# A change to a kernel

A Trainium2 kernel in raw Bass. Each change is traced through the code before it is run; then its result is given, and at the end why.

## The inputs

From the reference program:

~~~python
D_MODEL = 1024
BATCH = 1
SEQ = 256
DEPTH = 1
DEC_BATCH = 8
DEC_SEQ = 1
PAST_LEN = 1024
PAGE_SIZE = 128
N_HEADS_A = 8
HEAD_DIM_A = 64
MOBA_BLOCK = 256
MOBA_TOPK = 3
N_HEADS_B = 4
HEAD_DIM_B = 64
V_DIM_B = 2 * HEAD_DIM_B
WIDTH_A = N_HEADS_A * HEAD_DIM_A
WIDTH_B = N_HEADS_B * 2 * HEAD_DIM_B
D_IN = 3 * WIDTH_A + 3 * WIDTH_B + 2 * D_MODEL
D_FF = 2816
N_MOD = 9
Q_BLOCK = 128
RMS_EPS = 1e-6
kernel_name = "hybrid_moba_diffattn_macaron_step"
~~~

The reference program's inputs, by name, type and shape:

~~~text
x_prompt: float32 [1, 256, 1024]
x_sample: float32 [8, 1, 1024]
cache_k_moba: float32 [1, 80, 128, 8, 64]
cache_v_moba: float32 [1, 80, 128, 8, 64]
cache_k_diff: float32 [1, 80, 128, 4, 128]
cache_v_diff: float32 [1, 80, 128, 4, 128]
page_table: int32 [8, 8]
c_prompt: float32 [1, 1024]
c_sample: float32 [8, 1024]
w_ada: float32 [1, 1024, 9216]
b_ada: float32 [1, 9216]
norm_ffn1: float32 [1, 1024]
ffn1_w_gate: float32 [1, 1024, 2816]
ffn1_w_up: float32 [1, 1024, 2816]
ffn1_w_down: float32 [1, 2816, 1024]
norm_mix: float32 [1, 1024]
w_in: float32 [1, 1024, 5120]
qn_moba: float32 [1, 64]
kn_moba: float32 [1, 64]
qn_diff: float32 [1, 64]
kn_diff: float32 [1, 64]
lambda_q1: float32 [1, 64]
lambda_k1: float32 [1, 64]
lambda_q2: float32 [1, 64]
lambda_k2: float32 [1, 64]
subln_diff: float32 [1, 128]
w_branch_moba: float32 [1, 512, 1024]
w_branch_diff: float32 [1, 512, 1024]
w_out: float32 [1, 1024, 1024]
norm_ffn2: float32 [1, 1024]
ffn2_w_gate: float32 [1, 1024, 2816]
ffn2_w_up: float32 [1, 1024, 2816]
ffn2_w_down: float32 [1, 2816, 1024]
~~~

## The kernel

This version passes the check below. Parts that the changes do not touch are left out, as marked.

~~~python
from contextlib import ExitStack
import numpy as np
import concourse.bass as bass
from concourse import mybir
F32 = mybir.dt.float32
F32R = mybir.dt.float32r
I32 = mybir.dt.int32
ALU = mybir.AluOpType
ACT = mybir.ActivationFunctionType
AX = mybir.AxisListType
P = 128
D = 1024
KC = D // P
TP = 256
TS = 8
T = TP + TS
FF = 2816
FC = FF // P
NPAIR = FC // 2
# ... lines 20 to 22 left out
NPG = PAST // PAGE
NPHYS = 80
EPS = 1e-6
LAM_INIT = 0.2
# ... lines 27 to 33 stand in the diff
W_QKV, W_GATE, W_BR, W_OUT = 34, 46, 54, 58
W_FF2, W_DN2 = 62, 84
ADA_PRO = 4
def stream_plan():
    plan = []
    ada = lambda c: [("ada", c, 0), ("ada", c, 1)]
    for c in range(ADA_PRO):
# ... lines 41 to 57 stand in the diff
    for name, w in (("ident", 128), ("blockdiag", 128), ("ones", 128), ("half", 2), ("sel9", 9), ("sel8", 8), ("perm", 128),
                    ("negslope", 1), ("pageslope", 8), ("coef1", 1), ("coeflam", 1), ("rowA", 1), ("tri", 16),
                    ("dist", 384), ("distrow", 128), ("maskA", 512), ("maskB", 512)):
        CW[name] = (at, w)
        at += w
    return at
# ... lines 64 to 66 left out
def constants():
# ... lines 68 to 71 left out
    put("ident", np.eye(P))
    put("blockdiag", p[:, None] // 64 == p[None] // 64)
    put("ones", 1.0)
    put("half", np.stack([p < 64, p >= 64], 1))
# ... lines 76 to 89 left out
    d0 = np.where(k[None, :128] <= p[:, None], p[:, None] - k[None, :128], BIG)
    d1 = np.where(k[None] <= p[:, None] + 128, p[:, None] + 128 - k[None], BIG)
# ... lines 92 to 99 left out
class Chain:
    def __init__(self, eng, sem):
        self.eng, self.sem, self.base, self.n = eng, sem, 0, 0
    def link(self, ins):
        ins.then_inc(self.sem, 1)
        self.n += 1
        self.eng.wait_ge(self.sem, self.base + self.n)
    def enter(self, i, first, per):
        self.base, self.n, self.per = self.n + (i - first) * per, 0, per
        self.at = self.base
    def leave(self, before, count):
        assert self.n == self.per
        self.base, self.n = 0, before + count * self.per
def build(nc, A, O):
    ctx = ExitStack()
    with ctx:
        at = [((nc.sbuf_base + 31) // 32) * 32]
        end = nc.sbuf_usable_end
        def place(name, shape, dt=F32, where=None):
            size = int(np.prod(shape[1:])) * 4
            where = where if where is not None else at
            h = nc.alloc_sbuf_tensor_at(name, shape, dt, offset=where[0])
            where[0] = (where[0] + size + 31) // 32 * 32
            assert where[0] <= end, (name, where[0], end)
            return h
# ... lines 125 to 140 stand in the diff
        tmps = place("tmps", [P, 2, TS])
        region = at[0]
        r = [region]
        ahi = place("ahi", [P, FC, T], F32R, r)
        alo = place("alo", [P, FC, T], F32R, r)
        sil = place("sil", [P, 2, T], where=r)
        act = place("act", [P, 2, T], where=r)
        yst = place("yst", [P, 2, D], where=r)
        ysts = place("ysts", [TS, D], where=r)
        r = [region]
        xtok = place("xtok", [P, 2, D], where=r)
        xtoks = place("xtoks", [TS, D], where=r)
# ... lines 153 to 159 stand in the diff
        vtoks = place("vtoks", [TS, D], where=r)
        gT = place("gT", [P, 2 * KC, T], where=r)
        stat = place("stat", [P, 64], where=r)
        sall_at = r[0]
        sall = place("sall", [P, NPG, RW], where=r)
        area = r[0]
        qpad = [place(f"qpad{s}", [P, KC, 64], where=[sall_at + s * KC * 64 * 4]) for s in range(2)]
        r = [area]
        vT = place("vT", [P, 2, T], where=r)
        kst = place("kst", [P, 2, 256], where=r)
        ksts = place("ksts", [TS, 256], where=r)
        sqb = place("sqb", [P, 2, T], where=r)
        r = [area]
        kTs = [[place(f"kTs{a}{s}", [P, 512], where=r) for s in range(2)] for a in "AB"]
        r = [area]
        prob = place("prob", [P, PAST], where=r)
        b0 = place("b0", [P, P], where=r)
        ecur = place("ecur", [P, P], where=r)
        dcur = place("dcur", [TS, RW], where=r)
        plog = [place(f"plog{h}", [P, 384], where=r) for h in range(2)]
        pts_at = r[0]
        r = [area]
        om = place("om", [P, 2, 512], where=r)
        r = [pts_at]
        pts = [place(f"pts{h}", [P, 384], where=r) for h in range(2)]
        ncur = place("ncur", [P, 1], where=r)
        ev0 = place("ev0", [P, P], where=r)
        r = [area]
        osq = place("osq", [P, 4, T], where=r)
        bank = ctx.enter_context(nc.psum_tensor("bank", [P, 8, 512], F32))
        def C(name, lo=0, hi=None):
            a, w = CW[name]
            return const[:, a + lo:a + (w if hi is None else hi)]
        ident = C("ident")
        s_raw = [sem(f"raw_landed{s}") for s in range(SLOTS)]
        s_rows, s_crow, s_x, s_const = sem("rows_landed"), sem("crow_landed"), sem("x_landed"), sem("const_landed")
        s_hi, s_lo, s_gemm = sem("hi_ready"), sem("lo_ready"), sem("gemm_done")
# ... lines 197 to 208 left out
        s_turn, s_tok, s_rowout = sem("kv_turned"), sem("kv_tokens_ready"), sem("kv_rows_stored")
        s_qpad, s_kTp = sem("q_padded"), [sem(f"k_turned{a}") for a in "AB"]
        s_kv = [[sem(f"kv_landed{a}{s}") for s in range(KVS)] for a in "AB"]
        s_kTs, s_kS = [sem(f"k_turned_ready{a}") for a in "AB"], [sem(f"k_scored{a}") for a in "AB"]
        s_ncur = sem("own_scores_ready")
        s_sig, s_sigend = sem("gate_out"), sem("last_gates_ready")
        s_ecur, s_cur = sem("current_products"), sem("current_scores")
# ... lines 216 to 218 left out
        s_pv, s_pvd, s_om, s_ext = sem("v_used"), sem("sample_out"), sem("sample_masked"), sem("sample_extracted")
# ... lines 220 to 232 left out
        def ff_block(w, i):
            return km(w)[:, :, bass.ds(i * 256, 256)]
        def fixed_block(n):
            for first, w in ((W_DN1, down_w[0]), (W_DN2, down_w[1])):
                if first <= n < first + 12:
                    cb, third = divmod(n - first, 3)
                    k1 = min(FC, 8 * third + 8)
                    return km(w)[:, 8 * third:k1, cb * 256:cb * 256 + 256], k1 - 8 * third, 256
            if W_QKV <= n < W_BR:
                c = (n - W_QKV) * 256
                return km(A["w_in"])[:, :, c:c + 256], KC, 256
            if W_BR <= n < W_OUT:
                w = A["w_branch_diff"] if n >= W_BR + 2 else A["w_branch_moba"]
                c = (n - W_BR) % 2 * 512
                return km(w)[:, :, c:c + 512], 4, 512
            c = (n - W_OUT) * 256
            return km(A["w_out"])[:, :, c:c + 256], KC, 256
        def half_view(tensor, key, t):
            n = key[1]
            nk, w = (KC, 256) if W_FF1 <= n < W_DN1 or W_FF2 <= n < W_DN2 else fixed_block(n)[1:]
            return tensor[:, 0:nk * w].rearrange("p (k n) -> p k n", k=nk)[:, :, t * w // 2:(t + 1) * w // 2]
        def half_done(n, t):
# ... lines 255 to 270 stand in the diff
                eng.wait_ge(s_pv, 2 * (prev - 16) + ab + 1)
            load_half(eng, ab, (CACHE_K if use < 16 else CACHE_V)[ab], s, half, use)
        def chunk_of(ab, g):
            return (g + 2 * ab) % 4
        def turned_chunk(eng, ab, s, g, copy):
            eng.wait_ge(s_kTp[ab], NPG * s + g + 1)
            if NPG * s + g >= 2:
                eng.wait_ge(s_kS[ab], NPG * s + g - 1)
            copy(kTs[ab][g % 2][:, :], bank[:, 2 + 2 * (g % 2) + ab, :]).then_inc(s_kTs[ab], 1)
        def gate(eng, s, func):
            eng.wait_ge(s_gemm, half_done(W_GATE + s, 1))
            b = 2 if s == 7 else 0
            nc.scalar.activation(gT[:, 2 * s:2 * s + 2, :], bank[:, b:b + 2, 0:T], func).then_inc(s_sig, 1)
# ... lines 284 to 292 stand in the diff
                    sp.wait_ge(s_lo, half_done(prev[1], 1) + 2 * shift)
            def load_ada(c, half, key, shift=0):
                slot_free(key, shift)
                src = A["w_ada"][0].rearrange("(k p) n -> p k n", p=P)[:, 4 * half:4 * half + 4, bass.ds(c * 512, 512)]
                s = slot_of(key)
                sp.dma_start(raw[s][:, :].rearrange("p (k n) -> p k n", k=4), src).then_inc(s_raw[s], 16)
            def load_w(n):
                src, nk, w = fixed_block(n)
                slot_free(("w", n))
                s = slot_of(("w", n))
                sp.dma_start(raw[s][:, 0:nk * w].rearrange("p (k n) -> p k n", k=nk), src).then_inc(s_raw[s], 16)
            def load_ff(w, i, key, shift=0):
                slot_free(key, shift)
                s = slot_of(key)
                sp.dma_start(raw[s][:, :].rearrange("p (k n) -> p k n", k=KC), ff_block(w, i)).then_inc(s_raw[s], 16)
            for c in range(ADA_PRO):
                for half in range(2):
                    load_ada(c, half, ("ada", c, half))
            def ff1_step(i, first, rate):
                d = i - first if rate else 0
                load_ff(gate_w[0], i, ("w", W_FF1 + 2 * first), 2 * d)
                load_ada(ADA_PRO + i, 0, ("ada", ADA_PRO + first, 0), d)
                load_ada(ADA_PRO + i, 1, ("ada", ADA_PRO + first, 1), d)
                load_ff(up_w[0], i, ("w", W_FF1 + 2 * first + 1), 2 * d)
# ... lines 317 to 348 stand in the diff
                load_ff(up_w[1], i, ("w", W_FF2 + 2 * key_pair + 1), 2 * d)
            ff2_pair(0, 0, 0)
            ff2_pair(1, 1, 0)
            with sp.Fori(1, NPAIR // 2) as i:
                ff2_pair(2 * i, 2, 2 * (i - 1))
                ff2_pair(2 * i + 1, 3, 2 * (i - 1))
            ff2_pair(NPAIR - 1, NPAIR - 1, 0)
            for u in range(12):
                load_w(W_DN2 + u)
            for cb in range(4):
                sp.wait_ge(s_ys, 2 * (cb + 1))
                sp.dma_start(O["y_prompt"][0].rearrange("(a p) d -> p a d", p=P)[:, :, cb * 256:cb * 256 + 256],
                             yst[:, :, cb * 256:cb * 256 + 256]).then_inc(s_yout, 16)
                sp.dma_start(O["y_sample"][:, 0, cb * 256:cb * 256 + 256], ysts[:, cb * 256:cb * 256 + 256]).then_inc(s_yout, 16)
            sp.wait_ge(s_yout, 16 * 8)
            sp.wait_ge(s_rowout, 16 * 16)
        @block.gpsimd
# ... lines 366 to 372 stand in the diff
                ab, kind, p = u // 6, u % 6 // 2, u % 2
                if kind == 0:
                    continue
                turned += 1
                pool.wait_ge(s_tok, 2 * turned)
                c0 = 256 * p
                name = ("k", "v")[kind - 1] + ("_moba", "_diff")[ab]
                dst = O[name + "_prompt"][0, 0].rearrange("(a p) h d -> p a (h d)", p=P)[:, :, c0:c0 + 256]
                dsts = O[name + "_sample"][0, :, 0].rearrange("s h d -> s (h d)")[:, c0:c0 + 256]
                f0 = 512 * ab + c0
                src = kst[:, :, :] if kind == 1 else vtok[:, :, f0:f0 + 256]
# ... lines 384 to 390 stand in the diff
            a.dma_start(rows[:, :], A["params"]).then_inc(s_rows, 16)
            a.dma_start(crow[:, :], A["c_rows"]).then_inc(s_crow, 16)
            a.dma_start(xtok[:, :, :], A["x_prompt"][0].rearrange("(a p) d -> p a d", p=P)).then_inc(s_x, 16)
            a.dma_start(xtoks[:, :], A["x_sample"][:, 0, :]).then_inc(s_x, 16)
            def hi(n, t, key=None, d=0):
                key = key or ("w", n)
                s = slot_of(key)
                a.wait_ge(s_raw[s], landed(key) + 16 * d)
                if not (isinstance(n, int) and n < 2):
                    recut = isinstance(n, int) and n in (W_BR, W_BR + 1, W_OUT, W_OUT + 1)
                    a.wait_ge(s_gemm, half_done(n, 1 if recut else t) - 4)
                nc.scalar.activation(half_view(whi[key[1] % 2], key, t), half_view(raw[s], key, t), ACT.Copy).then_inc(s_hi, 1)
            def ada_row(c):
                a.wait_ge(s_ada, c + 1)
                if not (isinstance(c, int) and c == 0):
                    a.wait_ge(s_sel, c)
                nc.scalar.activation(adarow[:, :], bank[:, 4, :], ACT.Copy).then_inc(s_adarow, 1)
            def squares(cb, ready, count):
                a.wait_ge(ready, count)
                nc.scalar.activation(work[:, 2 * cb:2 * cb + 2, :], x[:, 2 * cb:2 * cb + 2, :], ACT.Square).then_inc(s_sq, 1)
            def root(ap, ready, count, done):
                a.wait_ge(ready, count)
# ... lines 413 to 418 left out
            def silu(i, base, pairs):
                a.wait_ge(s_gemm, half_done(base + 2 * i, 1))
# ... lines 421 to 423 left out
            def act_hi(i, pairs):
                a.wait_ge(s_act, pairs + i + 1)
                nc.scalar.activation(ahi[:, bass.ds(2 * i, 2), :], act[:, :, :], ACT.Copy).then_inc(s_ahi, 1)
            def ff_turn(i, base, pairs, key_i, d, ada):
# ... lines 428 to 430 left out
                if ada:
                    ada_row(ADA_PRO + i)
# ... lines 433 to 443 left out
            for c in range(ADA_PRO):
                ada_row(c)
# ... lines 446 to 452 left out
            with a.Fori(1, NPAIR - 1) as i:
                ff_turn(i, W_FF1, 0, 1, i - 1, True)
            ff_turn(NPAIR - 1, W_FF1, 0, NPAIR - 1, 0, True)
            def y_out(cb):
                a.wait_ge(s_yT, cb + 1)
                nc.scalar.activation(yst[:, :, cb * 256:cb * 256 + 256], bank[:, 4, :].rearrange("p (a n) -> p a n", a=2), ACT.Copy).then_inc(s_ys, 1)
# ... lines 459 to 466 stand in the diff
                        squares((m - 11) // 6, s_xup, (m - 11) // 6 + 1)
                    hi(first + m // 2, m % 2)
# ... lines 469 to 475 stand in the diff
                n = W_QKV + u
                ab, kind, p = u // 6, u % 6 // 2, u % 2
                hi(n + 1, 1)
# ... lines 479 to 486 stand in the diff
                src = bank[:, b:b + 2, 0:T]
                if kind < 2:
                    dst = (qT, kT)[kind]
# ... lines 490 to 498 left out
                if kind > 0:
                    toks += 1
            for s in range(TS):
# ... lines 502 to 508 left out
                if s < 6:
                    hi(W_GATE + s + 1, 1)
                    hi(W_GATE + s + 2, 0)
                if s == 6:
                    hi(W_GATE + 7, 1)
            hi(W_BR, 0)
            hi(W_BR, 1)
            gate(a, 6, ACT.Copy)
            hi(W_BR + 1, 0)
            hi(W_BR + 1, 1)
# ... lines 519 to 530 left out
            nc.scalar.activation(sall[:, :, 0:P], bank[:, 6:8, :].rearrange("p a (g r) -> p (a g) r", g=4), ACT.Copy).then_inc(s_pTs, 1)
            a.wait_ge(s_dps, 1)
            nc.scalar.activation(dcur[:, 0:P], bank[0:TS, 3, 0:P], ACT.Copy).then_inc(s_dcur, 1)
# ... lines 534 to 554 left out
            for m in range(4, 10):
                hi(W_BR + m // 2, m % 2)
            a.wait_ge(s_mix, 1)
            nc.scalar.activation(ahi[:, 0:4, :], gT[:, 0:4, :], ACT.Copy).then_inc(s_ahi, 1)
            hi(W_OUT + 1, 0)
            hi(W_OUT + 1, 1)
            a.wait_ge(s_mix, 2)
            nc.scalar.activation(ahi[:, 4:8, :], gT[:, 4:8, :], ACT.Copy).then_inc(s_ahi, 1)
            for m in range(4, 11):
                if m in (6, 8, 10):
                    squares((m - 6) // 2, s_xup, 5 + (m - 6) // 2)
                hi(W_OUT + m // 2, m % 2)
# ... lines 567 to 570 left out
            with a.Fori(0, NPAIR // 2) as i:
                ff_turn(2 * i, W_FF2, NPAIR, 0, i, False)
                ff_turn(2 * i + 1, W_FF2, NPAIR, 1, i, False)
            ff_turn(NPAIR - 1, W_FF2, NPAIR, NPAIR - 1, 0, False)
            down(W_DN2, False)
# ... lines 576 to 578 left out
        def _(v):
            ch = Chain(v, s_vch)
            dve = nc.vector
            def lo(n, t, key=None, d=0):
                key = key or ("w", n)
                s = slot_of(key)
                v.wait_ge(s_raw[s], landed(key) + 16 * d)
                v.wait_ge(s_hi, half_done(n, t))
                dve.tensor_tensor(half_view(wlo[key[1] % 2], key, t), half_view(raw[s], key, t), half_view(whi[key[1] % 2], key, t).bitcast(F32),
                                  ALU.subtract).then_inc(s_lo, 1)
            def mod_add(c):
                v.wait_ge(s_sel, c + 1)
                b = par[:, bass.ds(R_BADA + 4 * c, 4)].unsqueeze(2).broadcast_to([P, 4, 9])
                dve.tensor_tensor(mod[:, bass.ds(4 * c, 4), :], bank[:, 5, 0:36].rearrange("p (t m) -> p t m", t=4), b, ALU.add).then_inc(s_mod, 1)
# ... lines 593 to 600 left out
            def norm_rows(t):
# ... lines 602 to 604 left out
                ch.link(dve.tensor_tensor(ws, x[:, :, TP:T], rstd[:, 0:1, TP:T].broadcast_to([P, KC, TS]), ALU.mult))
# ... lines 606 to 620 left out
            def act_mul(i, base, pairs):
                v.wait_ge(s_sil, pairs + i + 1)
                v.wait_ge(s_gemm, half_done(base + 2 * i + 1, 1))
                dve.tensor_tensor(act[:, :, :], sil[:, :, :], bank[:, 2:4, 0:T], ALU.mult).then_inc(s_act, 1)
            def act_lo(i, ahis):
                v.wait_ge(s_ahi, ahis + i + 1)
                dve.tensor_tensor(alo[:, bass.ds(2 * i, 2), :], act[:, :, :], ahi[:, bass.ds(2 * i, 2), :].bitcast(F32), ALU.subtract).then_inc(s_alo, 1)
            def ff_turn(i, base, pairs, ahis, key_i, d, ada):
# ... lines 629 to 635 left out
                if ada:
                    mod_add(ADA_PRO + i)
# ... lines 638 to 656 left out
            dve.tensor_scalar(misc[:, 2:4], C("half"), misc[:, 0:1], None, ALU.mult).then_inc(s_par, 1)
# ... lines 658 to 670 left out
            for c in range(ADA_PRO):
                mod_add(c)
            v.wait_ge(s_mod, ADA_PRO)
# ... lines 674 to 679 left out
            with v.Fori(1, NPAIR - 1) as i:
                ff_turn(i, W_FF1, 0, 0, 1, i - 1, True)
            ff_turn(NPAIR - 1, W_FF1, 0, 0, NPAIR - 1, 0, True)
            def down(first, gate, ada):
                for m in range(3, 27 if ada else 24):
                    if ada and m == 4:
                        v.wait_ge(s_mod, 6)
                        ch.link(dve.tensor_scalar(mod[:, 2 * KC:3 * KC, :], mod[:, 2 * KC:3 * KC, :], 0.5, None, ALU.mult))
                        v.wait_ge(s_mod, 10)
                        coefficients(1, R_N2)
                    if m in (10, 16, 22):
# ... lines 691 to 705 stand in the diff
                if nk > 1:
                    v.wait_ge(s_qk, nk - 1)
                ch.link(dve.tensor_scalar(rstd[:, :, :], bank[:, 6:8, 0:T], 1.0 / 64, EPS, ALU.mult, ALU.add))
                dve.reciprocal(rstd[:, :, :], rstd[:, :, :]).then_inc(s_nvar, 1)
            def head_norm(u):
                ab, kind, p = u // 6, u % 6 // 2, u % 2
                v.wait_ge(s_nrstd, nk)
                dst = (qT, kT)[kind][:, 4 * ab + 2 * p:4 * ab + 2 * p + 2, :]
                g = 8 + 2 * kind + ab
                dve.scalar_tensor_tensor(out=dst, in0=dst, scalar=misc[:, g:g + 1], in1=rstd[:, :, :], op0=ALU.mult, op1=ALU.mult).then_inc(s_qk, 1)
            def tokens(u):
                ab, kind, p = u // 6, u % 6 // 2, u % 2
                v.wait_ge(s_turn, tk)
                f0 = 512 * ab + 256 * p
                if kind == 1 and tk > 1:
                    v.wait_ge(s_rowout, 32 * (tk - 1))
                dst = kst[:, :, :] if kind == 1 else vtok[:, :, f0:f0 + 256]
                dsts = ksts[:, :] if kind == 1 else vtoks[:, f0:f0 + 256]
                dve.tensor_copy(dst, bank[:, 4, :].rearrange("p (a n) -> p a n", a=2)).then_inc(s_tok, 1)
                dve.tensor_copy(dsts, bank[0:TS, 5, 0:256]).then_inc(s_tok, 1)
            for u in range(13):
                if u < 12:
                    lo(W_QKV + u + 1, 1)
                w = (u - 1) % 6 // 2
# ... lines 730 to 747 stand in the diff
            ch.link(ins)
            def pad_q(s):
                if s >= 2:
                    for ab in range(2):
                        v.wait_ge(s_kS[ab], NPG * (s - 1))
                for h in range(2):
                    ins = dve.tensor_scalar(qpad[s % 2][:, :, 30 + h], qT[:, :, TP + s], C("half", h, h + 1), None, ALU.mult)
# ... lines 755 to 760 left out
            for ab in range(2):
                for h in range(2):
                    ins = dve.tensor_scalar(ev0[:, :].rearrange("p (m s a h) -> p m s a h", m=4, s=TS, a=2)[:, :, :, ab, h], prod[:, 4 * ab:4 * ab + 4, :],
                                            C("half", h, h + 1), None, ALU.mult)
            ins.then_inc(s_ecur, 1)
            v.wait_ge(s_mod, ADAC)
# ... lines 767 to 771 left out
            for s in range(TS):
                for g in range(NPG):
                    turned_chunk(v, 1, s, g, dve.tensor_copy)
                    if g == 2 and 1 <= s < TS - 1:
                        pad_q(s + 1)
                if s < 6:
                    lo(W_GATE + s + 1, 1)
                    lo(W_GATE + s + 2, 0)
                if s == 6:
                    lo(W_GATE + 7, 1)
            for ab in range(2):
                v.wait_ge(s_kS[ab], NPG * TS)
# ... lines 784 to 806 left out
            lo(W_BR, 0)
            lo(W_BR, 1)
# ... lines 809 to 816 left out
            dve.memset(sall[:, :, P:RW], 0.0).then_inc(s_diag, 1)
            lo(W_BR + 1, 0)
            lo(W_BR + 1, 1)
# ... lines 820 to 831 left out
            for c in range(KC):
                for h in range(2):
# ... lines 834 to 840 left out
                    for seg, (e0, e1) in enumerate(((0, 128), (128, 384))):
# ... lines 842 to 855 left out
            v.wait_ge(s_ext, TS)
# ... lines 857 to 868 left out
            for q in range(4):
                ab, half = q // 2, q % 2
# ... lines 871 to 873 left out
                v.wait_ge(s_gemm, half_done(W_BR + q, 1))
                if q == 0:
                    v.wait_ge(s_sig, TS)
# ... lines 877 to 886 left out
            for half in range(2):
                v.wait_ge(s_ahi, NPAIR + half + 1)
                v.wait_ge(s_mix, half + 1)
                dve.tensor_tensor(alo[:, 4 * half:4 * half + 4, :], gT[:, 4 * half:4 * half + 4, :], ahi[:, 4 * half:4 * half + 4, :].bitcast(F32),
                                  ALU.subtract).then_inc(s_alo, 1)
            for m in range(2, 11):
                if m in (6, 8, 10):
                    cb = (m - 6) // 2
                    v.wait_ge(s_gemm, half_done(W_OUT + cb, 1))
                    x_update(2 * (cb % 2), 2 * cb, 5)
                lo(W_OUT + m // 2, m % 2)
            v.wait_ge(s_gemm, half_done(W_OUT + 3, 1))
# ... lines 899 to 901 left out
            with v.Fori(0, NPAIR // 2) as i:
                ff_turn(2 * i, W_FF2, NPAIR, NPAIR + 2, 0, i, False)
                ff_turn(2 * i + 1, W_FF2, NPAIR, NPAIR + 2, 1, i, False)
            ff_turn(NPAIR - 1, W_FF2, NPAIR, NPAIR + 2, NPAIR - 1, 0, False)
            down(W_DN2, 8, False)
        @block.tensor
        def _(pe):
            mm = nc.tensor.matmul
            def product(b, slot, k, w, col, xh, xl, start, stop):
# ... lines 911 to 913 left out
                mm(out, wh, xh, start=start, stop=False)
                mm(out, wh, xl, start=False, stop=False)
                return mm(out, wl, xh, start=False, stop=stop)
            def block_half(b, n, parity, half, xh, xl, nk=KC, w=256, k0=0, first=True, last=True, chunks=None):
                pe.wait_ge(s_lo, half_done(n, half))
                per = w // P // 2
                for t in range(half * per, half * per + per):
                    for k in range(nk):
                        if chunks and t == 0:
                            pe.wait_ge(chunks[0], chunks[1](k))
                        ins = product(b + t, parity, k, w, t * P, xh[:, k0 + k, :], xl[:, k0 + k, :], first and k == 0, last and k == nk - 1)
                ins.then_inc(s_gemm, 1)
            def ada(c, key_c=None, d=0):
                key_c = c if key_c is None else key_c
                if not (isinstance(c, int) and c == 0):
                    pe.wait_ge(s_adarow, c)
                for half in range(2):
                    key = ("ada", key_c, half)
                    s = slot_of(key)
                    pe.wait_ge(s_raw[s], landed(key) + 16 * d)
                    for j in range(4):
                        ins = mm(bank[32 * j:32 * j + 32, 4, :], csilu[:, 4 * half + j, :], raw[s][:, 512 * j:512 * j + 512], start=(half == 0), stop=(half == 1))
                ins.then_inc(s_ada, 1)
            def ada_turn(c):
                pe.wait_ge(s_adarow, c + 1)
                if not (isinstance(c, int) and c == 0):
                    pe.wait_ge(s_mod, c)
                for t in range(4):
                    ins = mm(bank[:, 5, 9 * t:9 * t + 9], adarow[:, P * t:P * t + P], C("sel9"), start=True, stop=True)
                ins.then_inc(s_sel, 1)
            def norm_sum(t, cb):
                pe.wait_ge(s_sq, 4 * t + cb + 1)
                for c in (2 * cb, 2 * cb + 1):
                    ins = mm(bank[:, 6, 0:T], C("ones"), work[:, c, :], start=(c == 0), stop=(c == KC - 1))
# ... lines 948 to 952 left out
            nc.tensor.transpose(bank[:, 7, 0:NROWS], rows[:, :], ident[0:NROWS, 0:NROWS])
            nc.tensor.transpose(bank[:, 6, 0:72], crow[:, :], ident[0:72, 0:72]).then_inc(s_parT, 1)
            pe.wait_ge(s_x, 32)
            for r2 in range(2):
                if r2:
                    pe.wait_ge(s_xfirst, 1)
                for q in range(4):
                    c = 4 * r2 + q
                    for tt in range(2):
                        nc.tensor.transpose(bank[:, q, P * tt:P * tt + P], xtok[:, tt, P * c:P * c + P], ident)
                    ins = nc.tensor.transpose(bank[:, q, TP:T], xtoks[:, P * c:P * c + P], ident[0:TS, 0:TS])
# ... lines 964 to 966 left out
            mm(bank[:, 6, 0:2], C("ones"), misc[:, 2:4], start=True, stop=True).then_inc(s_lamsum, 1)
            pe.wait_ge(s_lamexp, 1)
            ada(0)
            for cb in range(4):
                norm_sum(0, cb)
            ada_turn(0)
            for c in range(1, ADA_PRO):
                ada(c)
                ada_turn(c)
# ... lines 976 to 985 left out
            def ff1_turn(i, key_i, d, chunks=None):
                ff_gate(i, W_FF1 + 2 * i, 0, chunks)
                ada(ADA_PRO + i, ADA_PRO + key_i, d)
                ff_up(i, W_FF1 + 2 * i + 1, 0)
                ada_turn(ADA_PRO + i)
            ff1_turn(0, 0, 0, (s_hlo, lambda k: k + 1))
            with pe.Fori(1, NPAIR) as i:
                ff1_turn(i, 1, i - 1)
            def down(first, pairs, alos, xups, with_ada):
                for cb in range(4):
                    for third in range(3):
                        n = first + 3 * cb + third
                        if cb == 0:
                            pe.wait_ge(s_alo, alos - NPAIR + (4, 8, 11)[third])
                        if third == 0:
# ... lines 1001 to 1003 left out
                                pe.wait_ge(s_act, pairs)
                            else:
                                pe.wait_ge(s_xup, xups + cb - 1)
# ... lines 1007 to 1024 stand in the diff
                pe.wait_ge(s_xup, 8 + cb + 1)
                if cb:
                    pe.wait_ge(s_ys, 2 * cb)
                for t in range(2):
                    for tt in range(2):
                        nc.tensor.transpose(bank[:, 4, 256 * tt + P * t:256 * tt + P * t + P], x[:, 2 * cb + t, P * tt:P * tt + P], ident)
                    ins = nc.tensor.transpose(bank[0:TS, 5, P * t:P * t + P], x[:, 2 * cb + t, TP:T], ident)
                ins.then_inc(s_yT, 1)
            down(W_DN1, NPAIR, NPAIR, 0, True)
            nk = tk = 0
            for u in range(13):
                n = W_QKV + u
# ... lines 1037 to 1043 left out
                kind = w % 6 // 2
                if u > 0 and kind < 2:
# ... lines 1046 to 1048 left out
                    for t in range(2):
                        ins = mm(bank[:, 6 + t, 0:T], C("blockdiag"), sqb[:, t, :], start=True, stop=True)
# ... lines 1051 to 1054 left out
                if u > 0 and kind > 0:
                    ab, p = w // 6, w % 2
                    if kind == 1:
                        pe.wait_ge(s_qk, nk)
                    else:
# ... lines 1060 to 1066 stand in the diff
                        for tt in range(2):
                            nc.tensor.transpose(bank[:, 4, 256 * tt + P * t:256 * tt + P * t + P], src[:, P * tt:P * tt + P], ident)
# ... lines 1069 to 1079 stand in the diff
                for ab in range(2):
                    use = 2 * s + g // 4
                    m = chunk_of(ab, g)
                    if g % 4 == 0:
                        pe.wait_ge(s_kv[ab][use % KVS], kv_landed(use))
                    if NPG * s + g >= 2:
# ... lines 1086 to 1092 stand in the diff
                for ab in range(2):
                    m = chunk_of(ab, g)
                    at_ = 30 - (4 * s + 2 * ab)
                    pe.wait_ge(s_kTs[ab], NPG * s + g + 1)
                    mm(bank[32 * m:32 * m + 32, 6 + g // 4, :], qpad[s % 2][:, 4 * ab + m, at_:at_ + 32], kTs[ab][g % 2][:, :],
                       start=(s == 0 and g % 4 < 2), stop=(s == TS - 1 and g % 4 >= 2)).then_inc(s_kS[ab], 1)
            def gate_block(s):
# ... lines 1100 to 1103 left out
                for t in range(2):
                    block_half(2 if s == 7 else 0, W_GATE + s, (W_GATE + s) % 2, t, hhi, hlo)
            pe.wait_ge(s_proj, 12)
            pe.wait_ge(s_tok, 16)
# ... lines 1108 to 1111 left out
            for s in range(TS):
                for g in range(0, NPG, 2):
                    for ahead in (g + 2, g + 3):
                        if ahead < NPG:
                            chunk_turn(s, ahead)
                        elif s + 1 < TS:
# ... lines 1118 to 1124 left out
            def prompt_scores(c):
                for h in range(2):
                    r0, r1 = 64 * h, 64 * h + 64
                    mm(bank[:, h, 0:128], qT[r0:r1, c, 0:128], kT[r0:r1, c, 0:128], start=True, stop=True)
                    mm(bank[:, h, 128:384], qT[r0:r1, c, 128:256], kT[r0:r1, c, 0:256], start=True, stop=True).then_inc(s_psc, 1)
# ... lines 1130 to 1132 left out
            for g in range(NPG):
                ins = mm(bank[:, 6 + g // 4, P * (g % 4):P * (g % 4) + P], prob[:, P * g:P * g + P], C("perm"), start=True, stop=True)
            ins.then_inc(s_pT, 1)
            pe.wait_ge(s_diag, 2)
            pe.wait_ge(s_sig, TS)
            mm(bank[0:TS, 3, 0:P], C("sel8"), ecur[:, :], start=True, stop=True).then_inc(s_dps, 1)
# ... lines 1139 to 1141 left out
            for c in range(KC):
                if c:
                    pe.wait_ge(s_om, c)
                for half in range(2):
                    for ab in range(2):
                        use = 16 + 2 * c + half
# ... lines 1148 to 1154 stand in the diff
                    r0 = 16 * c + 8 * ab
                    ins = mm(bank[0:32, 4 + ab, :], dcur[:, r0:r0 + 32], vtoks[:, 512 * ab:512 * ab + 512], start=False, stop=True)
                ins.then_inc(s_pvd, 1)
                for h in range(2 if c < 4 else 1):
# ... lines 1159 to 1161 left out
                    for e in range(3):
                        ins = nc.tensor.transpose(bank[:, 6 + h, P * e:P * e + P], plog[h][:, P * e:P * e + P], ident)
# ... lines 1164 to 1169 left out
                for f in range(KC):
                    ins = mm(bank[:, 3, TS * f + c:TS * f + c + 1], om[:, f // 4, P * (f % 4):P * (f % 4) + P], C("ones", 0, 1), start=True, stop=True)
# ... lines 1172 to 1175 left out
                for h in range(2 if c < 4 else 1):
# ... lines 1177 to 1179 left out
                    mm(out[:, 0:TP], vtok[:, 0, v0:v0 + wd], pts[h][:, 0:256], start=True, stop=False)
                    ins = mm(out[:, 128:TP], vtok[:, 1, v0:v0 + wd], pts[h][:, 256:384], start=False, stop=True)
                ins.then_inc(s_po, 1)
            pe.wait_ge(s_osq, 1)
            for q in range(4):
                ins = mm(bank[:, 4 + q, 0:T], C("ones"), osq[:, q, :], start=True, stop=True)
            ins.then_inc(s_osum, 1)
            for q in range(4):
                n = W_BR + q
                ab, half = q // 2, q % 2
# ... lines 1190 to 1194 left out
                for t in range(2):
                    block_half(4 * half, n, n % 2, t, hhi, hlo, nk=4, w=512, k0=4 * ab)
            for cb in range(4):
                n = W_OUT + cb
# ... lines 1199 to 1202 left out
                for t in range(2):
                    block_half(2 * (cb % 2), n, n % 2, t, ahi, alo, chunks=(s_alo, lambda k: NPAIR + 1 + k // 4) if cb == 0 else None)
# ... lines 1205 to 1208 left out
            ff_gate(0, W_FF2, NPAIR, (s_hlo, lambda k: 2 * KC + k + 1))
            ff_up(0, W_FF2 + 1, NPAIR)
            with pe.Fori(0, NPAIR // 2) as i:
                for q in range(1, 3):
                    j = 2 * i + q
                    ff_gate(j, W_FF2 + 2 * j, NPAIR)
                    ff_up(j, W_FF2 + 2 * j + 1, NPAIR)
            down(W_DN2, 2 * NPAIR, 2 * NPAIR + 2, 8, False)
OUTS = [("y_prompt", (1, TP, D)), ("y_sample", (TS, 1, D)),
        ("k_moba_prompt", (1, 1, TP, 8, 64)), ("v_moba_prompt", (1, 1, TP, 8, 64)),
        ("k_diff_prompt", (1, 1, TP, 4, 128)), ("v_diff_prompt", (1, 1, TP, 4, 128)),
        ("k_moba_sample", (1, TS, 1, 8, 64)), ("v_moba_sample", (1, TS, 1, 8, 64)),
        ("k_diff_sample", (1, TS, 1, 4, 128)), ("v_diff_sample", (1, TS, 1, 4, 128))]
# ... lines 1222 to 1224 left out
def kernel(**inputs):
# ... lines 1226 to 1237 left out
    A = {k: nc.dram_tensor(f"in_{k}", a.shape, mybir.dt.from_np(a.dtype), kind="ExternalInput").ap() for k, a in arrays.items()}
    O = {k: nc.dram_tensor(f"out_{k}", s, F32, kind="ExternalOutput").ap() for k, s in OUTS}
    build(nc, A, O)
    r = run_bass_kernel_spmd(nc, [{f"in_{k}": a for k, a in arrays.items()}], core_ids=[0])
    return tuple(r.results[0][f"out_{k}"] for k, _ in OUTS)
~~~

## The check

Each version is built for the chip and then run in the instruction-level simulator with its race detector on. The run must end, and the outputs must be finite and agree with the reference within bounds. A version can fail by a data race, a semaphore race, a deadlock, NaN or inf, wrong values, a read of memory that it has not written, or a refusal by the build. The simulator fills memory that was never written with NaN and refuses most reads of bytes that still belong to an earlier tile. The race detector takes semaphore waits and drains, with what follows from them, as order. Queue order serves between TensorE's matmuls and transposes, except in the row-tile case below; on another engine it does not order a compute instruction's write after an earlier compute instruction's read, whatever the distance. It also counts as data races, when nothing orders them, two engines on one PSUM bank and 32-partition quadrant, reads included; two matmuls from different row tiles of one tiling mode into one bank and quadrant; and two Pool instructions in which different Q7 cores both read or both write the same 16 partitions, the cores being counted from each operand's start partition. A wait on an engine's compute instruction covers its earlier compute instructions. Most reads of SBUF or PSUM bytes last written under another tensor's name are refused, padding included.

## Change 1, to the kernel above

~~~diff
--- before.py
+++ after.py
@@ -27,7 +27,7 @@
 UNIT = 2048
 SLOTS = 4
 ADAC = NMOD * D // 512
-KVS = 2
+KVS = 3
 RW = 152
 BIG = 1e30
 W_FF1, W_DN1 = 0, 22
@@ -41,17 +41,30 @@
         plan += ada(c)
     for i in range(NPAIR):
         plan += [("w", W_FF1 + 2 * i)] + ada(ADA_PRO + i) + [("w", W_FF1 + 2 * i + 1)]
-    for i in range(2):
-        plan += [("w", W_DN1 + 6 * i + u) for u in range(6)] + ada(ADA_PRO + NPAIR + i)
-    plan += [("w", W_QKV + u) for u in range(6)] + ada(ADAC - 1)
-    plan += [("w", n) for n in range(W_QKV + 6, W_DN2 + 12)]
+    for i in range(3):
+        plan += [("w", W_DN1 + 4 * i + u) for u in range(4)] + ada(ADA_PRO + NPAIR + i)
+    plan += [("w", n) for n in range(W_QKV, W_DN2 + 12)]
     return plan
 PLAN = stream_plan()
-POS = {key: i for i, key in enumerate(PLAN)}
+def slots():
+    where, fills, before = {}, {}, {}
+    last = [None] * SLOTS
+    age, count = list(range(-SLOTS, 0)), [0] * SLOTS
+    for i, key in enumerate(PLAN):
+        lent = key[0] == "w" and W_GATE <= key[1] < W_OUT
+        s = min(range(SLOTS - 1 if lent else SLOTS), key=lambda j: age[j])
+        age[s] = i
+        count[s] += 1
+        where[key], fills[key], before[key] = s, count[s], last[s]
+        last[s] = key
+    return where, fills, before
+WHERE, FILLS, BEFORE = slots()
+LENT = SLOTS - 1
+LENT_LAST = max(n for kind, n, *_ in PLAN if kind == "w" and n < W_GATE and WHERE[(kind, n)] == LENT)
 def slot_of(key):
-    return POS[key] % SLOTS
+    return WHERE[key]
 def landed(key):
-    return 16 * (POS[key] // SLOTS + 1)
+    return 16 * FILLS[key]
 CW = {}
 def _columns():
     at = 0
@@ -125,16 +138,19 @@
         def sem(name):
             return ctx.enter_context(nc.semaphore(name))
         const = place("const", [P, NCONST])
+        raw_at = [at[0] + 4 * UNIT * s for s in range(SLOTS)]
         raw = [place(f"raw{s}", [P, UNIT]) for s in range(SLOTS)]
         whi = [place(f"whi{s}", [P, UNIT], F32R) for s in range(2)]
         wlo = [place(f"wlo{s}", [P, UNIT], F32R) for s in range(2)]
         x = place("x", [P, KC, T])
+        hhi_at = at[0]
         hhi = place("hhi", [P, KC, T], F32R)
         hlo = place("hlo", [P, KC, T], F32R)
         mod = place("mod", [P, NMOD * KC, 9])
         par = place("par", [P, NROWS])
         adarow = place("adarow", [P, 512])
         csilu = place("csilu", [P, KC, 32])
+        work_at = at[0]
         work = place("work", [P, KC, T])
         rstd = place("rstd", [P, 2, T])
         misc = place("misc", [P, 64])
@@ -153,7 +169,9 @@
         rows = place("rows", [NROWS, P], where=r)
         crow = place("crow", [72, P], where=r)
         r = [region]
-        kv = [[place(f"kv{a}{s}", [P, 4, 512], where=r) for s in range(KVS)] for a in "AB"]
+        kv = [[place(f"kv{a}{s}", [P, 4, 512], where=r) for s in range(KVS - 1)] for a in "AB"]
+        kv_lent = [place("kvA_lent", [P, 4, 512], where=[raw_at[LENT]]), place("kvB_lentK", [P, 4, 512], where=[work_at]),
+                   place("kvB_lentV", [P, 4, 512], where=[hhi_at])]
         qT = place("qT", [P, KC, T], where=r)
         kT = place("kT", [P, KC, T], where=r)
         vtok = place("vtok", [P, 2, D], where=r)
@@ -255,16 +273,27 @@
             return 2 * n + t + 1
         CACHE_K = (A["cache_k_moba"][0].rearrange("n t h d -> n t (h d)"), A["cache_k_diff"][0].rearrange("n t h d -> n t (h d)"))
         CACHE_V = (A["cache_v_moba"][0].rearrange("n t h d -> n t (h d)"), A["cache_v_diff"][0].rearrange("n t h d -> n t (h d)"))
+        def kv_slot(ab, use):
+            if use % KVS < KVS - 1:
+                return kv[ab][use % KVS]
+            return kv_lent[0 if ab == 0 else 1 if use < 16 else 2]
         def load_half(eng, ab, cache, s, half, use):
             for q in range(4):
                 g = 4 * half + q
                 page = eng.value_load(A["page_table"][s:s + 1, g:g + 1], min_val=0, max_val=NPHYS - 1)
-                eng.dma_start(kv[ab][use % KVS][:, q, :], cache[bass.ds(page, 1)].rearrange("a t d -> (a t) d")).then_inc(s_kv[ab][use % KVS], 16)
+                eng.dma_start(kv_slot(ab, use)[:, q, :], cache[bass.ds(page, 1)].rearrange("a t d -> (a t) d")).then_inc(s_kv[ab][use % KVS], 16)
         def kv_landed(use):
             return 64 * (use // KVS + 1)
         def kv_load(eng, ab, use):
             s, half = divmod(use % 16, 2)
             prev = use - KVS
+            if use == KVS - 1:
+                if ab == 0:
+                    eng.wait_ge(s_lo, half_done(LENT_LAST, 1))
+                else:
+                    eng.wait_ge(s_ecur, 1)
+            if ab == 1 and use >= 16 and use % KVS == KVS - 1 and use - KVS < 16:
+                eng.wait_ge(s_gemm, half_done(W_GATE + 7, 1))
             if 0 <= prev < 16:
                 eng.wait_ge(s_kTs[ab], 4 * prev + 4)
             elif prev >= 16:
@@ -284,9 +313,11 @@
         @block.sync
         def _(sp):
             def slot_free(key, shift=0):
-                if POS[key] < SLOTS:
+                prev = BEFORE[key]
+                if prev is None:
                     return
-                prev = PLAN[POS[key] - SLOTS]
+                if slot_of(key) == LENT and key[0] == "w" and prev[0] == "w" and prev[1] < W_GATE <= key[1]:
+                    sp.wait_ge(s_pv, 2 * (4 * TS - 1 - (4 * TS - 1 - (KVS - 1)) % KVS - 16) + 1)
                 if prev[0] == "ada":
                     sp.wait_ge(s_ada, prev[1] + 1 + shift)
                 else:
@@ -317,32 +348,31 @@
             ff1_step(0, 0, 0)
             with sp.Fori(1, NPAIR) as i:
                 ff1_step(i, 1, 1)
-            for i in range(2):
-                for u in range(6):
-                    load_w(W_DN1 + 6 * i + u)
+            for i in range(3):
+                for u in range(4):
+                    load_w(W_DN1 + 4 * i + u)
                 c = ADA_PRO + NPAIR + i
                 for half in range(2):
                     load_ada(c, half, ("ada", c, half))
             for u in range(6):
                 load_w(W_QKV + u)
-            for half in range(2):
-                load_ada(ADAC - 1, half, ("ada", ADAC - 1, half))
             sp.wait_ge(s_gemm, half_done(W_QKV - 1, 1))
-            for use in range(KVS):
+            for use in range(KVS - 1):
                 kv_load(sp, 0, use)
             for u in range(6, 12):
                 load_w(W_QKV + u)
             for n in range(W_GATE, W_GATE + 3):
                 load_w(n)
+            kv_load(sp, 0, KVS - 1)
             for s in range(TS):
                 load_w(W_GATE + 3 + s)
                 kv_load(sp, 0, 2 * s + KVS)
                 kv_load(sp, 0, 2 * s + KVS + 1)
-            for n in range(W_BR + 3, W_BR + 6):
-                load_w(n)
             for use in range(2 * TS + KVS, 4 * TS):
                 kv_load(sp, 0, use)
-            for n in range(W_BR + 6, W_FF2):
+                if use == 2 * TS + KVS:
+                    load_w(W_BR + 3)
+            for n in range(W_OUT, W_FF2):
                 load_w(n)
             def ff2_pair(i, key_pair, d):
                 load_ff(gate_w[1], i, ("w", W_FF2 + 2 * key_pair), 2 * d)
@@ -366,7 +396,7 @@
         def _(pool):
             pool.dma_start(const[:, :], A["consts"]).then_inc(s_const, 16)
             pool.wait_ge(s_gemm, half_done(W_QKV - 1, 1))
-            for use in range(KVS):
+            for use in range(KVS - 1):
                 kv_load(pool, 1, use)
             turned = 0
             for u in range(12):
@@ -384,7 +414,7 @@
                 srcs = ksts[:, :] if kind == 1 else vtoks[:, f0:f0 + 256]
                 pool.dma_start(dst, src).then_inc(s_rowout, 16)
                 pool.dma_start(dsts, srcs).then_inc(s_rowout, 16)
-            for use in range(KVS, 4 * TS):
+            for use in range(KVS - 1, 4 * TS):
                 kv_load(pool, 1, use)
         @block.scalar
         def _(a):
@@ -459,8 +489,8 @@
                 nc.scalar.activation(ysts[:, cb * 256:cb * 256 + 256], bank[0:TS, 5, 0:256], ACT.Copy).then_inc(s_ys, 1)
             def down(first, ada):
                 for m in range(3, 27 if ada else 24):
-                    if ada and m == 17:
-                        ada_row(ADA_PRO + NPAIR)
+                    if ada and m in (12, 20):
+                        ada_row(ADA_PRO + NPAIR + (m - 12) // 8)
                     if not ada and m in (14, 20):
                         y_out((m - 14) // 6)
                     if ada and m in (11, 17, 23):
@@ -469,7 +499,7 @@
             down(W_DN1, True)
             squares(3, s_xup, 4)
             root(rstd[:, 0, :], s_var, 2, s_rstd)
-            ada_row(ADA_PRO + NPAIR + 1)
+            ada_row(ADAC - 1)
             norm_hi(1)
             nsq = toks = 0
             for u in range(12):
@@ -479,8 +509,6 @@
                 hi(n + 2, 0)
                 if u and (u - 1) % 6 < 4:
                     root(rstd[:, :, :], s_nvar, nsq, s_nrstd)
-                if u == 7:
-                    ada_row(ADAC - 1)
                 b = 2 * (u % 2)
                 c0 = 4 * ab + 2 * p
                 a.wait_ge(s_gemm, half_done(n, 1))
@@ -691,15 +719,15 @@
                         cb = (m - 10) // 6
                         v.wait_ge(s_gemm, half_done(first + 3 * cb + 2, 1))
                         x_update(2 * (cb % 2), 2 * cb, gate)
-                    if ada and m == 20:
-                        mod_add(ADA_PRO + NPAIR)
+                    if ada and m in (15, 23):
+                        mod_add(ADA_PRO + NPAIR + (m - 15) // 8)
                     lo(first + m // 2, m % 2)
                 v.wait_ge(s_gemm, half_done(first + 11, 1))
                 x_update(2, 6, gate)
             down(W_DN1, 2, True)
             variance(1)
             norm_rows(1)
-            mod_add(ADA_PRO + NPAIR + 1)
+            mod_add(ADAC - 1)
             nk = tk = 0
             def head_variance(u):
                 v.wait_ge(s_nsum, nk)
@@ -730,18 +758,13 @@
                 if u > 0 and w < 2:
                     nk += 1
                     head_variance(u - 1)
-                if u == 6:
-                    tk += 1
-                    tokens(u - 1)
                 if u < 12:
                     lo(W_QKV + u + 2, 0)
                 if u > 0 and w < 2:
                     head_norm(u - 1)
-                if u > 0 and w > 0 and u != 6:
+                if u > 0 and w > 0:
                     tk += 1
                     tokens(u - 1)
-                if u == 8:
-                    mod_add(ADAC - 1)
             v.wait_ge(s_qk, 8)
             for buf in range(2):
                 ins = dve.memset(qpad[buf][:, :, :], 0.0)
@@ -1007,18 +1030,19 @@
                         nk = min(FC - 8 * third, 8)
                         for t in range(2):
                             block_half(2 * (cb % 2), n, n % 2, t, ahi, alo, nk=nk, k0=8 * third, first=(third == 0), last=(third == 2))
-                        if with_ada and (cb, third) == (1, 2):
-                            ada(ADA_PRO + NPAIR)
-                        if with_ada and (cb, third) == (2, 1):
-                            ada_turn(ADA_PRO + NPAIR)
+                        u = 3 * cb + third
+                        if with_ada and u in (3, 7):
+                            ada(ADA_PRO + NPAIR + u // 4)
+                        if with_ada and u in (5, 9):
+                            ada_turn(ADA_PRO + NPAIR + u // 8)
                         if with_ada and cb and third == 1:
                             norm_sum(1, cb - 1)
                         if not with_ada and cb and third == 1:
                             y_turn(cb - 1)
                 if with_ada:
-                    ada(ADA_PRO + NPAIR + 1)
+                    ada(ADAC - 1)
                     norm_sum(1, 3)
-                    ada_turn(ADA_PRO + NPAIR + 1)
+                    ada_turn(ADAC - 1)
                 else:
                     y_turn(3)
             def y_turn(cb):
@@ -1060,7 +1084,7 @@
                         pe.wait_ge(s_proj, w + 1)
                     if tk:
                         pe.wait_ge(s_tok, 2 * tk)
-                    if tk == 4:
+                    else:
                         pe.wait_ge(s_mod, ADAC)
                     for t in range(2):
                         src = kT[:, 4 * ab + 2 * p + t, :] if kind == 1 else vT[:, t, :]
@@ -1069,11 +1093,6 @@
                         ins = nc.tensor.transpose(bank[0:TS, 5, P * t:P * t + P], src[:, TP:T], ident)
                     ins.then_inc(s_turn, 1)
                     tk += 1
-                if u == 6:
-                    pe.wait_ge(s_tok, 8)
-                    ada(ADAC - 1)
-                if u == 7:
-                    ada_turn(ADAC - 1)
             pe.wait_ge(s_ecur, 1)
             mm(bank[:, 7, 0:1], ev0[:, :], C("ones", 0, 1), start=True, stop=True).then_inc(s_cur, 1)
             def chunk_turn(s, g):
@@ -1086,7 +1105,7 @@
                         pe.wait_ge(s_kTs[ab], NPG * s + g - 1)
                     b = 2 + 2 * (g % 2) + ab
                     for q in range(4):
-                        ins = nc.tensor.transpose(bank[:, b, P * q:P * q + P], kv[ab][use % KVS][:, q, P * m:P * m + P], ident)
+                        ins = nc.tensor.transpose(bank[:, b, P * q:P * q + P], kv_slot(ab, use)[:, q, P * m:P * m + P], ident)
                     ins.then_inc(s_kTp[ab], 1)
             def chunk_scores(s, g):
                 pe.wait_ge(s_qpad, s + 1)
@@ -1148,7 +1167,7 @@
                         pe.wait_ge(s_kv[ab][use % KVS], kv_landed(use))
                         r0 = 16 * c + 8 * ab
                         for q in range(4):
-                            ins = mm(bank[32 * q:32 * q + 32, 4 + ab, :], sall[:, 4 * half + q, r0:r0 + 32], kv[ab][use % KVS][:, q, :],
+                            ins = mm(bank[32 * q:32 * q + 32, 4 + ab, :], sall[:, 4 * half + q, r0:r0 + 32], kv_slot(ab, use)[:, q, :],
                                      start=(half == 0), stop=(half == 1 and q > 0))
                         ins.then_inc(s_pv, 1)
                 for ab in range(2):
~~~

### Trace

1. The diff in order.
 - `KVS` 2→3: three cache slots per side, three `s_kv` semaphores per side.
 - `stream_plan`: ada chunks 15, 16, 17 each follow four down weights. Nothing of ada is left in QKV.
 - `slots()` replaces `POS % SLOTS`: raw slot 3 is skipped for weights 46..57.
 - `raw_at`, `hhi_at`, `work_at`, `kv_lent`: third slots laid over raw3, work and hhi.
 - `kv_slot`, and new waits in `kv_load`.
 - `slot_free`: extra `s_pv` wait.
 - SP and Pool load order.
 - ACT `ada_row` at m=12 and 20, then 17; DVE `mod_add` at m=15 and 23, then 17; tokens(5) moved later.
 - PE `ada` at u=3, 7 and `ada_turn` at u=5, 9, then 17; QKV ada removed; `s_mod` wait at the first turn; reads go through `kv_slot`.

2. Placement. A cache slot is 4*512*4 = 8192 bytes. raw3 is UNIT*4 = 8192 bytes. work and hhi are 8*264*4 = 8448 bytes. `raw_at` is taken after const, at a 32-byte multiple, and 8192 keeps it aligned, so it equals raw3's address. The region still holds two slots per side (`range(KVS - 1)`), so nothing grows.

3. Slot table. Ada prologue takes positions 0..7, pairs 8..51, down 52..69, w34 is at 70, w45 at 81. All are position mod 4. w34..w37 take slots 2, 3, 0, 1. Slot 3 gets w35, w39, w43, so `LENT_LAST` is 43. At w46 the ages are slot0=80, slot1=81, slot2=78, so w46, w47, w48 take 2, 0, 1, repeating to w57 in slot 1. w58 takes slot 3 (before = w43), w59 slot 2, w60 slot 0, w61 slot 1, w62 slot 3, then period four. Does the FF2 Fori still fit? One trip loads four weights, one fill per slot. `2*shift` is 8(i-1), matching eight halves, and `landed(key) + 16*d` matches one fill. It fits. FF1 trips also hold four units.

4. Down with ada on DN1. The loads are w22-25, ada15 (slots 0, 1), w26-29, ada16 (slots 2, 3), w30-33, ada17 (slots 0, 1).
 - PE u=3, after w25: `ada(15)` needs `s_adarow` 15 and slots freed by lo of w22 and w23. ACT m=12 then copies the row before `hi(28,0)`. w28's slot needs `s_ada` 16, already signalled. ACT reaches m=12 because m=11 needs only gemm of w25.
 - PE u=5, after w27: `ada_turn(15)` (5//8=0) needs `s_adarow` 16 from m=12 and `s_mod` 15. lo(27,1) is DVE m=11, ahead of `mod_add(15)` at m=15. No cycle.
 - PE u=7, after w29: `ada(16)`; lo(29,1) is DVE m=15, issued after `mod_add(15)`, whose `s_sel` 16 came at u=5. `norm_sum(1,1)` follows and needs `s_sq` 6 from ACT m=17, before ACT m=20. ACT m=17 needs `s_xup` 2 from DVE m=16, which needs gemm of w27. Closed.
 - PE u=9: `ada_turn(16)` (9//8=1) needs `s_adarow` 17 (ACT m=20) and `s_mod` 16 (DVE m=15). DVE m=23 waits for `s_sel` 17; lo(31,1) was m=19. DVE m=22 waits for gemm of w30. Closed.
 - End: `ada(17)`, `norm_sum(1,3)`, `ada_turn(17)`. ACT does squares(3), root, `ada_row(17)`; root depends on the norm sum, issued before the turn. `ada_turn(17)` needs `s_mod` 17 from m=23. DVE then adds 17. w36 and w37 wait for `s_ada` 18; `hi(36,0)` comes at QKV u=0, after `ada_row(17)`. No hang.

5. PSUM banks 4 and 5. Ada uses bank 4 and its turn bank 5. The first token transpose into both has tk=0 and waits for `s_mod` 18. That is DVE's read of bank 5, which follows `s_sel` 18, which follows `s_adarow` 18, ACT's read of bank 4. Both readers are ordered. For tk>0, `s_tok` 2*tk covers them. tokens(5) at the end of u=6 has the same shape as tokens(4) at u=5. The removed `ada_row`, `mod_add`, `ada` and `ada_turn` for 17 vanish together, and the s_mod total stays 18.

6. SP order, QKV to gates. w46 needs lo(42), w47 lo(44), w48 lo(45,1). Then use 2 goes to raw3 after `s_lo` of (43,1). `lo` waits for `s_hi` and the landed DMA, so both raw3 readers and the old write are ordered.
 - s=0: w49 (slot 2) needs lo(46,1), DVE QKV u=11; uses 3, 4 need turned chunks of uses 0, 1.
 - s=3: w52 needs lo(49,1), end of DVE s=2; uses 9, 10 replace 6, 7, read at s=3. s=4 needs uses 8 and 9: 8 was issued in trip 2 and 9 waits only for use 6.
 - s=7: w56 needs lo(53,1), issued at s=6; uses 17, 18 need `s_kTs` 60 and 64.
 - Then use 19 waits for `s_pv` 1, and w57 follows. Could PV of use 16 need w57? Its hi is in `for m in range(4, 10)`, placed after the W_BR and W_BR+1 work, and its gemm is after PE's c loop. w57's slot needs lo(54,1), issued before the loop. No cycle.

7. w58 over kvA_lent. The wait is 2*(31 - 29%3 - 16)+1 = 2*13+1 = 27. Use 29 is the last with remainder 2, and its ab=0 increment is number 2*13+0+1 = 27. The weight therefore overwrites raw3 only after PE's last read. SP issues w58 after use 31, which needs PV of use 28 only. hi(58) reads bytes newly written under raw3.

8. kv semaphores. Slot 2 receives uses 2, 5, 8, 11, 14, 17: use 17 waits for 64*(5+1)=384, the sixth group of four DMAs. Every refill waits for a consumer of the previous use (`s_kTs` or `s_pv`), so no increment of a later use can meet an earlier wait. The Trainium skill's DMA page warns about two DMAs in flight sharing one semaphore; only the full count of 64 is awaited here, and refills cannot overlap that wait.

9. kvB_lentK on work, uses 2, 5, 8, 11, 14. Pool waits for `s_ecur` 1 first, DVE's last current-token product; the earlier norm readers of work precede QKV gemms, hence `s_qk` and that increment. Pool waits after all row stores, and neither DVE nor PE needs use 2 before `s_ecur`. The printed later write is `squares` at W_OUT, behind `s_xup` 5 and PE work after the K turns. Lines 767-771 and the attention-output lines are left out; whether they touch work in the K phase cannot be read.

10. kvB_lentV on hhi, uses 17, 20, 23, 26, 29. Use 17 waits for `s_gemm` of (W_GATE+7, 1), PE's last gate read of hhi. K uses up to 15 and use 16 are already issued, and gate 7 needs no V page, so no hang. hhi is read by branch blocks after the c loop, holding attention output. Its writes stand in left-out lines. The diff sum (`s_osq`, over full T) and the wait for the sample extraction (`s_ext` TS) come after the loop, which fits a split written after use 29 is read at c=6; a split of prompt columns inside the loop would collide, and no printed line shows one.

11. Weighing. Counts, slots, banks and queue orders all close. The riskiest access is kvB_lentV on hhi: its start is closed by `eng.wait_ge(s_gemm, half_done(W_GATE + 7, 1))`, its end rests on unprinted split lines. Second is work during the K turns. No printed line yields a fault, so the forecast is a pass.

Verdict before the run: it passes the check (chance of passing: 80 in 100).

### Result

The version passed the check.

## Why change 1 passed

A near version deadlocked:

~~~text
DeadlockException: Deadlock detected!
simulate(): machine quiescent with 40 timeline(s) still parked — deadlock:
  Core 0: SP waits for PE, PE waits for SP.
  The program has branches, so an instruction said to be still to come may never run.
  Core 0: SP is stuck at I-1644 (EventSemaphore, just before kernel.py:334): v_used (Sem173) is 6 and must be >= 27. PE I-10858 (Matmult, kernel.py:1170) would add 1, b
~~~

From that version to this one:

~~~diff
--- before.py
+++ after.py
@@ -369,9 +369,9 @@
                 kv_load(sp, 0, 2 * s + KVS)
                 kv_load(sp, 0, 2 * s + KVS + 1)
-            for n in range(W_BR + 3, W_BR + 6):
-                load_w(n)
             for use in range(2 * TS + KVS, 4 * TS):
                 kv_load(sp, 0, use)
-            for n in range(W_BR + 6, W_FF2):
+                if use == 2 * TS + KVS:
+                    load_w(W_BR + 3)
+            for n in range(W_OUT, W_FF2):
                 load_w(n)
             def ff2_pair(i, key_pair, d):
~~~

The easiest place to break is the load of weight 58 (`W_OUT`) into slot 3. It is the first weight to return there after weight 43, because `lent` keeps 46 to 57 out. Before that load, `slot_free` waits for `s_pv` to reach 2 * (31 - 2 - 16) + 1 = 27, which is PE's use of side A of V page-half 29.

SP itself issues the side A cache loads, so that wait is safe only once SP has issued use 29. Here `for n in range(W_OUT, W_FF2)` stands after the whole loop over uses 19 to 31. Inside the loop the only weight load is `load_w(W_BR + 3)`. That is weight 57, in slot 1, and it waits only for the low half of weight 54.

The near version ran `for n in range(W_BR + 3, W_BR + 6)`, weights 57, 58 and 59, before that loop. SP had then issued V uses 16, 17 and 18 only, and two increments per use give 6. The message shows exactly this: `v_used` is 6 and must be at least 27, with SP and PE waiting on each other. PE needed use 19, which stood behind SP's own wait. The rule comes from the code and the message: an in-order queue must not wait on work that needs its later loads.

On a chip. No chip run of this version is shown, and a pass in the simulator leaves that open.

The trace in hindsight. The forecast was right. Step 7 decided it: the target of 27 and "SP issues w58 after use 31" both recount correctly, and step 6 places weight 57 correctly.

Step 4 is false in "m=11 needs only gemm of w25": ACT at m=11 also runs `squares(0, s_xup, 1)`, which needs DVE's m=10 update and so the gemm of w24. It still closes.

Steps 9 and 10 rested on left-out lines about `work` and `hhi`. The pass settles both doubts for the simulator. Step 11 ranked the `hhi` overlay as riskiest, while the near version's run shows that the order of the weight 58 load was easy to break.

To carry over. When a weight slot is lent to cache pages that the same DMA queue loads, find the first weight that takes the slot back. Check that every page load of that queue that its semaphore target depends on is issued earlier on that queue.
